# A change to a kernel

A Trainium2 kernel in raw Bass. Each change is traced through the code before it is run; then its result is given, and at the end why.

## The inputs

From the reference program:

~~~python
D_MODEL = 1024
BATCH = 1
SEQ = 256
DEPTH = 1
D_MIX = D_MODEL
ATTN_WIDTH = D_MIX // 2
HGRN_WIDTH = D_MIX - ATTN_WIDTH
ATTN_HEAD_DIM = 64
N_Q_HEADS = ATTN_WIDTH // ATTN_HEAD_DIM
N_KV_HEADS = 2
KV_WIDTH = N_KV_HEADS * ATTN_HEAD_DIM
WINDOW = 128
ATTN_BLOCK = 128
HGRN_HEAD_DIM = 128
N_HGRN_HEADS = HGRN_WIDTH // HGRN_HEAD_DIM
HGRN_CHUNK = 64
N_EXPERTS = 32
TOP_K = 4
D_EXPERT = D_MODEL
SWIGLU_LIMIT = 7.0
SWIGLU_ALPHA = 1.702
LN_EPS = 1e-5
RMS_EPS = 1e-6
DEEPNORM_ALPHA = (2.0 * DEPTH) ** 0.25
DEEPNORM_BETA = (8.0 * DEPTH) ** -0.25
IN_WIDTHS = (ATTN_WIDTH, KV_WIDTH, KV_WIDTH, HGRN_WIDTH, HGRN_WIDTH, HGRN_WIDTH, HGRN_WIDTH, HGRN_WIDTH)
IN_COLS = sum(IN_WIDTHS)
IN_SPLITS = tuple(int(c) for c in np.cumsum(IN_WIDTHS)[:-1])
kernel_name = 'hymba_swa_hgrn2_moe_encoder'
_drawn_inputs = setup_inputs
def setup_inputs(seed: int = 0) -> dict:
    key = jax.random.key(seed)
    ks = jax.random.split(key, 20)
    f32 = jnp.float32
    nrm = lambda k, shape, sc: jax.random.normal(k, shape, f32) * sc
    col_scale = jnp.concatenate([
        jnp.full((w,), sc, f32) for w, sc in zip(
            IN_WIDTHS, (1.0, 1.0, DEEPNORM_BETA, 1.0, DEEPNORM_BETA, 1.0, 1.0, 1.0))])
    return {
        'x': nrm(ks[0], (BATCH, SEQ, D_MODEL), 1.0),
        'emb_ln_g': 1.0 + nrm(ks[1], (D_MODEL,), 0.02),
        'emb_ln_b': nrm(ks[2], (D_MODEL,), 0.02),
        'w_in': nrm(ks[3], (DEPTH, D_MODEL, IN_COLS), D_MODEL ** -0.5) * col_scale,
        'attn_sink': nrm(ks[4], (DEPTH, N_Q_HEADS), 0.5),
        'hgrn_lb_logits': nrm(ks[5], (2, DEPTH + 1, HGRN_WIDTH), 0.1),
        'hgrn_norm_g': 1.0 + nrm(ks[6], (DEPTH, HGRN_WIDTH), 0.02),
        'w_out': nrm(ks[7], (DEPTH, D_MIX, D_MODEL), D_MIX ** -0.5 * DEEPNORM_BETA),
        'ln1_g': 1.0 + nrm(ks[8], (DEPTH, D_MODEL), 0.02),
        'ln1_b': nrm(ks[9], (DEPTH, D_MODEL), 0.02),
        'w_router': nrm(ks[10], (DEPTH, D_MODEL, N_EXPERTS), D_MODEL ** -0.5),
        'b_router': nrm(ks[11], (DEPTH, N_EXPERTS), 0.01),
        'w_up': nrm(ks[12], (DEPTH, N_EXPERTS, D_MODEL, 2 * D_EXPERT), D_MODEL ** -0.5),
        'b_up': nrm(ks[13], (DEPTH, N_EXPERTS, 2 * D_EXPERT), 0.01),
        'w_down': nrm(ks[14], (DEPTH, N_EXPERTS, D_EXPERT, D_MODEL), D_EXPERT ** -0.5 * DEEPNORM_BETA),
        'b_down': nrm(ks[15], (DEPTH, N_EXPERTS, D_MODEL), 0.01),
        'ln2_g': 1.0 + nrm(ks[16], (DEPTH, D_MODEL), 0.02),
        'ln2_b': nrm(ks[17], (DEPTH, D_MODEL), 0.02),
    }
def setup_inputs(seed=0):
    import zlib
    import numpy as np
    out = dict(_drawn_inputs(seed))
    spreads = {}
    factors = {'attn_sink': 4.59,
     'hgrn_norm_g': 4.64,
     'b_router': 2.935,
     'b_up': 8.0,
     'b_down': 8.0,
     'ln2_g': 2.864,
     'ln2_b': 2.874}
    for name, (base, spread) in spreads.items():
        noise = np.random.default_rng([zlib.crc32(name.encode()), seed]).standard_normal(out[name].shape)
        drawn = base * np.exp(spread * noise) if base else spread * noise
        out[name] = __import__('jax').numpy.asarray(drawn.astype(out[name].dtype))
    for name, factor in factors.items():
        out[name] = (out[name] * factor).astype(out[name].dtype)
    return out
~~~

## The kernel

This version passes the check below. Parts that the changes do not touch are left out, as marked.

~~~python
from contextlib import ExitStack
import concourse.bass as bass
from concourse import mybir
F32 = mybir.dt.float32
F32R = mybir.dt.float32r
BF16 = mybir.dt.bfloat16
I32 = mybir.dt.int32
U32 = mybir.dt.uint32
ALU = mybir.AluOpType
ACT = mybir.ActivationFunctionType
AX_X = mybir.AxisListType.X
P = 128
# ... lines 13 to 21 left out
def counted(eng, sem):
    state = {"n": 0}
    def tick(ins):
        state["n"] += 1
        ins.then_inc(sem, 1)
    def settle():
        eng.wait_ge(sem, state["n"])
    def link(ins):
        tick(ins)
        settle()
    return link, tick, settle, state
def encoder_layer(nc, x, emb_ln_g, emb_ln_b, w_in, attn_sink, hgrn_lb_logits, hgrn_norm_g, w_out,
                  ln1_g, ln1_b, w_router, b_router, w_up, b_up, w_down, b_down, ln2_g, ln2_b, out):
    D = x.shape[2]
    KT = D // P
    TT = x.shape[1] // P
# ... lines 38 to 59 left out
    with ExitStack() as ctx:
        def sb(name, shape, dt=F32):
            return ctx.enter_context(nc.sbuf_tensor(name, shape, dt))
        def sem(name):
            return ctx.enter_context(nc.semaphore(name))
        bank = [ctx.enter_context(nc.psum_tensor(f"bank{i}", [P, 512], F32)) for i in range(8)]
        with nc.sbuf_tensor("ring_r", [P, CHUNKS, CW], F32R) as ring_r, \
                nc.sbuf_tensor("wbuf_r", [P, WBUF // 2, 4096], F32R) as wbuf_r, \
                nc.sbuf_tensor("hT_r", [P, KT, TOK], F32R), \
                nc.sbuf_tensor("X_r", [P, TT, D], F32R), \
                nc.sbuf_tensor("tail_r", [P, 4 * NH * TOK + 2 * TT * D], F32R) as tail_r:
# ... lines 71 to 96 left out
        glu, lin, sig = (wbuf[:, 0, o:o + 512] for o in (1536, 3072, 3584))
        act_ = sig
        X = sb("X", [P, TT, D])
# ... lines 100 to 109 left out
        h_high, h_low = (tail_r[:, o:o + KT * TOK].rearrange("p (k n) -> p k n", k=KT) for o in (2 * NH * TOK, 4 * NH * TOK + 2 * D))
        def w_high(u):
            return halves_r[:, 6 + (u - SPLIT[0]) % 4, :]
        def w_low(u):
            return wbuf_r[:, u % WBUF // 2, u % 2 * 2048:(u % 2 + 1) * 2048]
        tail_mem = sb("tail_mem", [P, 4 * NH * TOK + 2 * TT * D])
        lncat = tail_mem[:, 4 * NH * TOK:]
        lnp = lncat[:, 0:2 * D].rearrange("p (i n) -> p i n", i=2)
        ln2p = wbuf[:, 1, 0:2 * D].rearrange("p (i n) -> p i n", i=2)
        kpad = lnp[:, 0, :].rearrange("p (g o n) -> p g o n", g=NG, o=2)
        attT = lncat[:, 2 * D:3 * D].rearrange("p (k n) -> p k n", n=TOK)
        rec = lncat[:, 3 * D:4 * D].rearrange("p (t n) -> p t n", t=TT)
        mixa = tail_mem[:, 0:4 * NH * TOK]
        qhT = mixa[:, 0:1024]
        ih = mixa[:, 3072:4096].rearrange("p (t n) -> p t n", t=TT)
        gz = mixa[:, 2048:3072].rearrange("p (t n) -> p t n", t=TT)
        qaT = mixa[:, 1024:2048].rearrange("p (j n) -> p j n", j=HQ // 2)
        BUFS = CHUNKS + 4
        FIXED = NE - 2
        FIRST_DOUBLE = 6
        va = sb("va", [P, TT, P])
        ident = sb("ident", [P, P])
        ident_a = sb("ident_a", [P, P])
        ones = sb("ones", [P, P])
        below = sb("below", [P, P])
        maskF = sb("maskF", [P, P])
        maskB = sb("maskB", [P, P])
        dist = sb("dist", [P, TT, TOK])
        iota_s = sb("iota_s", [P, 2, SLOTS])
        part = sb("part", [P, 1])
        epsc = sb("epsc", [P, 2])
        warm = sb("warm", [P, 1])
        normg = sb("normg", [P, HW])
        wr = sb("wr", [P, KT, NE])
        br = sb("br", [P, NE])
        sink = sb("sink", [P, HQ])
        rows = sb("rows", [32, P])
        ln1rows = sb("ln1rows", [2 * KT, P])
        embT = sb("embT", [P, 2, KT])
        lnT = sb("lnT", [P, 2, KT])
        gb = sb("gb", [P, 2, NE])
        gmean = sb("gmean", [P, NE])
        lbt = sb("lbt", [P, 2, 2, NH])
        lb = sb("lb", [P, 2, NH])
        oml = sb("oml", [P, 2, NH])
        lbs = sb("lbs", [P, 2, NH])
        lbe = sb("lbe", [P, 2, 2, NH])
        st = sb("st", [P, TT, 2, 6])
        mv = sb("mv", [P, TT, 2])
        rstd = sb("rstd", [P, TT])
        mx = sb("mx", [P, QPG])
        nm, den, es, rden = (sb(n, [P, 2, QPG]) for n in ("nm", "den", "es", "rden"))
        decay = sb("decay", [P, 2, NH * NC])
        ssq = sb("ssq", [P, TT, NH])
        rr = sb("rr", [P, TT, NH])
        lg = sb("lg", [P, TT, NE])
        m8 = sb("m8", [P, TT, 8])
# ... lines 167 to 172 stand in the diff
        gate = sb("gate", [P, TT, NE])
        key = sb("key", [P, TT, NE])
        cnt = sb("cnt", [NE, 8])
        esel = sb("esel", [P, NPASS])
        base = sb("base", [NE, NPASS])
        plan = sb("plan", [1, NPASS + 2], I32)
        xg = dist[:, :, :].rearrange("p t n -> p (t n)")
        wtmp = dist[:, 0, :].rearrange("p (k e) -> p k e", k=KT)
        bsel = sb("bsel", [P, SLOTS], BF16)
        trio = sb("trio", [P, NE])
        putT = sb("putT", [P, TOK])
# ... lines 184 to 190 stand in the diff
                 "y_normed stored dve_step act_step pool_step tail_step").split()
        s = {n: sem(n) for n in names}
        win_in = [sem(f"win_in{i}") for i in range(WBUF)]
        proj_read = [sem(f"proj_read{i}") for i in range(len(GROUPS))]
        job_read = [sem(f"job_read{i}") for i in range(4)]
        chunk_in = [sem(f"chunk_in{i}") for i in range(BUFS)]
        BATCH = [(t, g) for t in range(TT) for g in range(NG)]
        def two(kind, b):
            return [(kind, b, 0), (kind, b, 1)]
        def two_of(name):
            return [("proj", name, 0), ("proj", name, 1)]
        STEPS = [("hT", 0, 0), ("hT", 0, 1), ("first", 0, 0), ("hT", 1, 0), ("hT", 1, 1), ("first", 0, 1), ("first", 1, 0)]
        STEPS += [("first", 1, 1), ("proj", "qa", 1), ("proj", "kv", 0)] + two_of("zf0") + two("score", 0) + two("score", 1)
        STEPS += two_of("zf1") + two("pT", 0) + two("score", 2)
        STEPS += two_of("qh") + two("pT", 1) + two("score", 3)
        STEPS += [("proj", "ih", 0), ("pv", 0, 0), ("proj", "ih", 1)] + two("pT", 2) + two("kpT", 0)
        STEPS += [("proj", "zg", 0)] + two("kpT", 1) + two("aT", 0) + two("aT", 1) + [("lnT", 0, 0)] + two("pT", 3)
        STEPS += [("proj", "zg", 1), ("pv", 1, 0), ("kv", 0, 0), ("kv", 1, 0)]
        STEPS += [("kv", 0, 1), ("kv", 1, 1), ("mix", 1, (0, 0)), ("kv", 0, 2), ("kv", 1, 2), ("mix", 1, (0, 1)), ("gsum", 0, 0)]
        STEPS += [("o", 0, 0), ("mix", 0, (0, 0)), ("mix", 0, (0, 1)), ("catT", 2, 0), ("o", 1, 0)]
        STEPS += [("mix", 0, (1, 0)), ("catT", 3, 0), ("mix", 0, (1, 1)), ("mix", 1, (1, 0)), ("mix", 1, (1, 1))]
        STEPS += two("x1T", 0) + two("x1T", 1) + two("logit", 0) + two("logit", 1)
        jobs = [x for x in STEPS if x[0] not in ("first", "proj", "mix", "logit")]
        J = {j: n for n, j in enumerate(jobs)}
        def job_is_done(eng, j):
            eng.wait_ge(s["job_done"], J[j] + 1)
        def job_is_read(eng, j):
            eng.wait_ge(job_read[J[j] % 4], J[j] // 4 + 1)
        def job_bank(j):
            return bank[J[j] % 4]
        def read(ins, j):
            ins.then_inc(job_read[J[j] % 4], 1)
        rank_bank = (bank[1], bank[6])
        def proj_bank(name, i):
            return bank[4 + 2 * (GI[name] % 2) + i]
        def kpt(d):
            return hg[d]["Dl"].rearrange("p (t n) -> p t n", t=TT)
        def a_of(d):
            return hg[d]["A"][:, 0:TT * NH * HG_CHUNK].rearrange("p (t h n) -> p t h n", t=TT, h=NH)
        def unit_is_done(eng, name, half=1):
            eng.wait_ge(s["proj_done"], UI[name, half if (name, 1) in UI else 0] + 1)
        def tiles_of(ap, c):
            return ap.rearrange("p (h c n) -> p c h n", h=2, c=2)[:, c]
        def pair(name, c):
            return proj_bank(name, c)[:, :].rearrange("p (h n) -> p h n", h=2)
        def chunk_of(d, i):
            return i if d == 0 else NC - 1 - i
        w_in_v = w_in[0].rearrange("(k p) n -> p k n", p=P)
        w_out_v = w_out[0].rearrange("(k p) n -> p k n", p=P)
        up_v = w_up[0].rearrange("e (j p a) n -> e j p (a n)", p=P, a=4)
        dn_v = w_down[0].rearrange("e (p a) n -> e p (a n)", p=P)
        x_v = x[0].rearrange("(t p) n -> p t n", p=P)
        out_v = out[0].rearrange("(t p) n -> p t n", p=P)
        block = ctx.enter_context(nc.Block())
        ring8, wbuf8 = (m[:, :, :].rearrange("p c n -> p (c n)") for m in (ring, wbuf))
        def buffer(n, units=1):
# ... lines 247 to 293 left out
        def _(sp):
            for t in range(TT):
                sp.dma_start(X[:, t, :], x_v[:, t, :]).then_inc(s[f"x_in{t}"], 16)
# ... lines 297 to 337 left out
            sp.wait_ge(s["mix_done"], 2 * TT)
            load_chunk(sp, 7)
            sp.wait_ge(s["job_done"], J["catT", 3, 0] + 1)
            sp.wait_ge(s["x1_ready"], 2 * TT)
# ... lines 342 to 353 left out
            for i, v in enumerate((ln2_g, ln2_b)):
                sp.dma_start(ln2p[:, i, :], v[0].partition_broadcast(P)).then_inc(s["ln2_in"], 16)
# ... lines 356 to 368 left out
            for t in range(TT):
                for n in range(2):
                    w = slice(n * D // 2, (n + 1) * D // 2)
                    sp.wait_ge(s["y_normed"], 2 * t + n + 1)
                    sp.dma_start(out_v[:, t, w], X[:, t, w]).then_inc(s["stored"], 16)
            sp.wait_ge(s["stored"], 16 * 2 * TT)
        @block.gpsimd
        def _(pool):
# ... lines 377 to 379 left out
            const(g.memset(epsc[:, 0:1], LN_EPS))
            const(g.memset(epsc[:, 1:2], RMS_EPS))
# ... lines 382 to 414 left out
        def _(act):
            a = nc.scalar
            link, tick, settle, _ = counted(act, s["act_step"])
# ... lines 418 to 420 left out
            def ln_std(n, t):
                act.wait_ge(s["var_ready"], 2 * n + t + 1)
                a.activation(rstd[:, t:t + 1], mv[:, t, 1:2], ACT.Sqrt, bias=epsc[:, 0:1]).then_inc(s["std_ready"], 1)
            def preload(f):
                link(a.activation(warm[:, :], epsc[:, 0:1], f))
# ... lines 426 to 430 left out
            preload(ACT.Sqrt)
            ln_std(0, 0)
            act.wait_ge(s["hT_params"], 1)
            for t in range(TT):
                if t == 1:
                    ln_std(0, 1)
                job_is_done(act, ("hT", t, 0))
                for k in range(4):
                    ins = a.activation(hT[:, k, t * P:(t + 1) * P], job_bank(("hT", t, 0))[:, k * P:(k + 1) * P],
                                       ACT.Identity, bias=embT[:, 1, k:k + 1], scale=embT[:, 0, k:k + 1])
                    if k < 3:
                        tick(ins)
                    if k == 2:
                        settle()
                read(ins, ("hT", t, 0))
            def high(u):
# ... lines 447 to 449 left out
                a.copy(w_high(u), w_raw(u)).then_inc(s["w_high_ready"], 1)
            high(1)
            for i in range(2):
                for t in range(TT):
                    job_is_read(act, ("hT", t, i))
                a.copy(h_high[:, 4 * i:4 * i + 4, :], hT[:, 4 * i:4 * i + 4, :]).then_inc(s["h_high_ready"], 1)
# ... lines 456 to 462 left out
            for i, g in enumerate((ln1_g, ln1_b)):
                act.dma_start(ln1rows[i * KT:(i + 1) * KT, :], g[0].rearrange("(k p) -> k p", p=P)).then_inc(s["ln1rows_in"], 16)
            act.wait_ge(s["lbm_ready"], 1)
            a.activation(lbe[:, :, :, :], lbe[:, :, :, :], ACT.Exp).then_inc(s["lb_exp"], 1)
            def sig_gate(d):
                name = f"zf{d}"
                unit_is_done(act, name)
                tick(a.activation(tiles_of(hg[d]["k"], 0), pair(name, 0), ACT.Sigmoid))
# ... lines 471 to 474 left out
            def exps(d):
                act.wait_ge(s["exps_in"], 2 * d + 1)
                a.activation(hg[d]["qrel"], hg[d]["A"], ACT.Exp).then_inc(s["k_ready"], 1)
                a.activation(hg[d]["krel"], hg[d]["A"], ACT.Exp, scale=-1.0).then_inc(s["k_ready"], 1)
# ... lines 479 to 481 left out
            def probs(b):
                act.wait_ge(s["mx_ready"], b + 1)
                for j in range(QPG):
                    sc = score[b % 2][:, j * TOK:(j + 1) * TOK]
                    tick(a.activation(sc, sc, ACT.Exp, bias=nm[:, b % 2, j:j + 1], scale=DH ** -0.5,
                                      accum_out=den[:, b % 2, j:j + 1]))
                settle()
# ... lines 489 to 514 left out
            tick(a.copy(tiles_of(q4, 0), pair("qa", 0)))
# ... lines 516 to 542 left out
            preload(ACT.Sqrt)
            for t in range(TT):
                job_is_done(act, ("o", t, 0))
                for h in range(NH):
                    w = slice(h * P, (h + 1) * P)
                    ins = a.activation(scanm[:, t * HW + h * P:t * HW + (h + 1) * P], job_bank(("o", t, 0))[:, w], ACT.Square,
                                       accum_out=ssq[:, t, h:h + 1])
                    tick(ins)
                settle()
                a.activation(rr[:, t, :], ssq[:, t, :], ACT.Sqrt, bias=epsc[:, 1:2], scale=1.0 / P).then_inc(s["rms_std"], 1)
# ... lines 553 to 556 left out
            ln_std(1, 0)
            turned("x1T", 0, 0)
            turned("x1T", 0, 1)
            turned("x1T", 1, 0)
            turned("x1T", 1, 1)
            ln_std(1, 1)
            preload(ACT.Exp)
            act.wait_ge(s["top_ready"], 1)
            for t in range(TT):
                a.activation(g4[:, t, :], m8[:, t, 0:TOPK], ACT.Exp, bias=nm0[:, t:t + 1],
                             accum_out=gs[:, t:t + 1]).then_inc(s["g4_ready"], 1)
            def tokens_out(p):
                act.wait_ge(s["gath_done"], p + 1)
                a.copy(xg, bank[0][:, :]).then_inc(s["xg_ready"], 1)
            def tokens_in(p):
                act.wait_ge(s["xT_ps"], p + 1)
                a.copy(xT.rearrange("p (c i) s -> p i c s", c=2),
                       bank[1][:, :].rearrange("p (i c s) -> p i c s", i=4, c=2)).then_inc(s["xT_ready"], 1)
            def activated(p):
                for n in range(2):
                    act.wait_ge(s["glu_ready"], 2 * p + n + 1)
                    w = slice(n * 256, n * 256 + 256)
                    a.activation(sig[:, w], glu[:, w], ACT.Sigmoid, scale=SIG_ALPHA).then_inc(s["sig_ready"], 1)
            def summed(used, b=2):
                act.wait_ge(s["chunk_used"], used)
                a.copy(ysb, bank[b][:, :]).then_inc(s["y_ready"], 1)
            def act_turned(p):
                act.wait_ge(s["actT_ps"], p + 1)
                a.copy(actT, bank[3][:, :]).then_inc(s["actT_ready"], 1)
            def gates_turned(p, b=2):
                act.wait_ge(s["put_ps"], p + 2)
                a.copy(putT[:, :], bank[b][:, 0:TOK]).then_inc(s["put_ready"], 1)
            def expert_pass(p):
                activated(p)
                summed(p * CHUNKS + used(down_at(-1, DNC - 1)))
                tokens_out(p + 1)
                act_turned(p)
                tokens_in(p + 1)
                gates_turned(p)
            tokens_out(0)
            tokens_in(0)
            preload(ACT.Sigmoid)
            act.wait_ge(s["plan_ready"], 3)
            act.wait_ge(s["bias_in"], 32)
            act.sem_inc(s["put_ready"], 1)
            act.sem_inc(s["y_ready"], 1)
            last_pass = act.value_load(plan[0:1, NPASS + 1:NPASS + 2], min_val=NE - 1, max_val=NPASS - 2)
            activated(0)
            gates_turned(0)
            tokens_out(1)
            act_turned(0)
            tokens_in(1)
            with act.Fori(1, last_pass) as p:
                expert_pass(p)
            activated(last_pass)
            preload(ACT.Sqrt)
            summed(last_pass * CHUNKS + used(down_at(-1, DNC - 1)))
# ... lines 614 to 621 stand in the diff
            link, tick, settle, vstate = counted(dve, s["dve_step"])
            def norm_stats(src, t):
                for h in range(2):
                    tick(v.bn_stats(st[:, t, h, :], src[:, t, h * 512:(h + 1) * 512]))
                settle()
                v.bn_aggr(mv[:, t, :], st[:, t, :, :]).then_inc(s["var_ready"], 1)
            def turned(kind, t, i):
                job_is_done(dve, (kind, t, i))
                read(v.tensor_copy(hT[:, 4 * i:4 * i + 4, t * P:(t + 1) * P],
                                   job_bank((kind, t, i))[:, :].rearrange("p (k n) -> p k n", k=4)), (kind, t, i))
            def centred(t):
                dve.wait_ge(s["std_ready"], t + 1)
                link(v.reciprocal(rstd[:, t:t + 1], rstd[:, t:t + 1]))
                v.tensor_scalar(X[:, t, :], X[:, t, :], mv[:, t, 0:1], rstd[:, t:t + 1], ALU.subtract,
                                ALU.mult).then_inc(s["h_ready"], 1)
            def scaled_out(t):
                job_is_done(dve, ("hT", t, 1))
                for k in range(4):
                    ins = v.tensor_scalar(hT[:, 4 + k, t * P:(t + 1) * P], job_bank(("hT", t, 1))[:, k * P:(k + 1) * P],
                                          embT[:, 0, 4 + k:5 + k], embT[:, 1, 4 + k:5 + k], ALU.mult, ALU.add)
                    if k < 3:
                        tick(ins)
                    if k == 2:
                        settle()
                read(ins, ("hT", t, 1))
            dve.wait_ge(s["x_in0"], 16)
            norm_stats(X, 0)
            centred(0)
            dve.wait_ge(s["lb_ps"], 1)
            v.tensor_copy(embT[:, :, :], bank[7][:, 16:32].rearrange("p (m k) -> p m k", m=2)).then_inc(s["hT_params"], 1)
            dve.wait_ge(s["x_in1"], 16)
            norm_stats(X, 1)
            dve.wait_ge(s["hT_params"], 1)
            scaled_out(0)
            centred(1)
            tick(v.tensor_copy(lbt[:, :, :, :], bank[7][:, 0:16].rearrange("p (d i h) -> p d i h", d=2, i=2)))
            settle()
            scaled_out(1)
            def low(u):
                dve.wait_ge(s["w_high_ready"], u - SPLIT[0] + 1)
                v.tensor_tensor(w_low(u), w_raw(u), w_high(u).bitcast(F32), ALU.subtract).then_inc(s["w_low_ready"], 1)
            low(1)
            for i in range(2):
                dve.wait_ge(s["h_high_ready"], i + 1)
                for t in range(TT):
                    job_is_read(dve, ("hT", t, i))
                k4 = slice(4 * i, 4 * i + 4)
                v.tensor_tensor(h_low[:, k4, :], hT[:, k4, :], h_high[:, k4, :].bitcast(F32),
                                ALU.subtract).then_inc(s["h_low_ready"], 1)
            low(2)
            def embedded(t):
                link(v.tensor_tensor(X[:, t, :], X[:, t, :], lnp[:, 0, :], ALU.mult))
                link(v.tensor_tensor(X[:, t, :], X[:, t, :], lnp[:, 1, :], ALU.add))
            link(v.tensor_tensor(lbs[:, :, :], lbt[:, :, 0, :], lbt[:, :, 1, :], ALU.max))
            v.tensor_tensor(lbe[:, :, :, :], lbt[:, :, :, :],
                            lbs[:, :, :].unsqueeze(2).broadcast_to([P, 2, 2, NH]), ALU.subtract).then_inc(s["lbm_ready"], 1)
            dve.wait_ge(s["consts"], CONSTS)
            link(v.tensor_tensor(trio[:, :], ident[:, 0:NE], ident[:, NE:2 * NE], ALU.add))
            link(v.tensor_tensor(trio[:, :], trio[:, :], ident[:, 2 * NE:3 * NE], ALU.add))
# ... lines 681 to 687 left out
            link(v.tensor_tensor(lbs[:, :, :], lbe[:, :, 0, :], lbe[:, :, 1, :], ALU.add))
            link(v.reciprocal(lbs[:, :, :], lbs[:, :, :]))
            link(v.tensor_tensor(lb[:, :, :], lbe[:, :, 0, :], lbs[:, :, :], ALU.mult))
            link(v.tensor_scalar(oml[:, :, :], lb[:, :, :], -1.0, 1.0, ALU.mult, ALU.add))
# ... lines 692 to 694 left out
            for g in range(NG):
                for o in range(2):
                    tick(v.tensor_copy(kpad[o * DH:(o + 1) * DH, g, o, :], proj_bank("kv", 0)[g * DH:(g + 1) * DH, 0:TOK]))
            tick(v.tensor_copy(va[:, :, :], proj_bank("kv", 1)[:, 0:TOK].rearrange("p (t n) -> p t n", t=TT)))
            settle()
# ... lines 700 to 702 left out
            def bias_rest(r, n):
                dve.wait_ge(s["bup_split"], 2 * n - 1)
                v.tensor_tensor(braw[r, :], braw[r, :], bsplit16[r, :], ALU.subtract).then_inc(s["bias_left"], 1)
            def cseq(ap):
                return ap.rearrange("p (c n) -> p c n", n=HG_CHUNK)
            def gates(d):
                dve.wait_ge(proj_read[GI[f"zf{d}"]], 1)
                B = hg[d]
                for h in range(NH):
                    w = slice(h * TOK, (h + 1) * TOK)
                    tick(v.tensor_scalar(B["qe"][:, w], B["k"][:, w], oml[:, d, h:h + 1], lb[:, d, h:h + 1], ALU.mult, ALU.add))
                settle()
                v.tensor_scalar(B["k"], B["qe"], -1.0, 1.0, ALU.mult, ALU.add).then_inc(s["logf_ready"], 1)
            def rescaled(d):
# ... lines 717 to 719 left out
                link(v.tensor_tensor_scan(B["C"][:, way], scanm, B["C"][:, way], 0.0, ALU.mult, ALU.add))
# ... lines 721 to 723 left out
                v.tensor_tensor(cseq(B["A"]), C3, C3[:, :, ref:ref + 1].broadcast_to(shape),
                                ALU.subtract).then_inc(s["exps_in"], 1)
                v.tensor_tensor(cseq(B["Dl"]), C3[:, :, last:last + 1].broadcast_to(shape), C3,
                                ALU.subtract).then_inc(s["exps_in"], 1)
            def q_in():
                unit_is_done(dve, "qh")
                tick(v.tensor_copy(tiles_of(qhT, 0), pair("qh", 0)))
                tick(v.tensor_copy(tiles_of(qhT, 1), pair("qh", 1)))
                settle()
                dve.sem_inc(proj_read[GI["qh"]], 1)
            def scaled(d):
# ... lines 735 to 737 left out
                tick(v.tensor_copy(decay[:, d, :], cseq(B["qe"])[:, :, last]))
# ... lines 739 to 741 left out
                tick(v.memset(a_of(d), 0.0))
                settle()
                v.tensor_tensor(B["qe"], B["qe"], qhT, ALU.mult).then_inc(s["S_ready"], 1)
            def scores(b):
# ... lines 746 to 748 left out
                for h in range(2):
                    job_is_done(dve, ("score", b, h))
                    for q in range(2):
                        head = g * QPG + 2 * q + h
                        slope = 2.0 ** (-8.0 * (head + 1) / HQ)
                        ins = v.scalar_tensor_tensor(
                            out=score[b % 2][:, (2 * q + h) * TOK:(2 * q + h + 1) * TOK], in0=dist[:, t, :],
                            scalar=slope * DH ** 0.5, in1=job_bank(("score", b, h))[:, q * TOK:(q + 1) * TOK],
                            op0=ALU.mult, op1=ALU.add)
                        if q == 0:
                            tick(ins)
                    read(ins, ("score", b, h))
                settle()
# ... lines 762 to 766 left out
                link(v.tensor_tensor(es[:, b % 2, :], sink[:, g * QPG:(g + 1) * QPG], mx[:, :], ALU.subtract))
                v.tensor_scalar(nm[:, b % 2, :], mx[:, :], -1.0, None, ALU.mult).then_inc(s["mx_ready"], 1)
            def shared(b):
                dve.wait_ge(s["prob_ready"], b + 1)
                link(v.tensor_tensor(den[:, b % 2, :], den[:, b % 2, :], es[:, b % 2, :], ALU.add))
# ... lines 772 to 782 left out
            def states(d, i):
# ... lines 784 to 787 left out
                else:
                    job_is_read(dve, ("kv", d, i - 1))
                    for h in range(NH):
                        w = slice(h * P, (h + 1) * P)
                        ins = v.scalar_tensor_tensor(out=S(d, i)[:, w], in0=S(d, i - 1)[:, w],
                                                     scalar=decay[:, d, h * NC + c:h * NC + c + 1], in1=ps[:, w],
                                                     op0=ALU.mult, op1=ALU.add)
                        if h < NH - 1:
                            tick(ins)
# ... lines 797 to 813 left out
            tick(v.tensor_copy(ih[:, 0, :], proj_bank("ih", 0)[:, :]))
# ... lines 815 to 826 left out
            tick(v.tensor_reduce(gb[:, 1, :], wtmp.rearrange("p k e -> p e k"), AX_X, ALU.add))
            link(v.tensor_tensor(wr[:, :, :], wr[:, :, :], each(0), ALU.mult))
            link(v.tensor_reduce(gb[:, 0, :], wr[:, :, :].rearrange("p k e -> p e k"), AX_X, ALU.add))
            dve.sem_inc(s["gsum_in"], 1)
# ... lines 831 to 843 left out
            tick(v.tensor_tensor(br[:, :], gsum[:, NE:2 * NE], br[:, :], ALU.add))
            link(v.tensor_scalar(gmean[:, :], gsum[:, 0:NE], 1.0 / D, None, ALU.mult))
            dve.sem_inc(job_read[J["gsum", 0, 0] % 4], 1)
            v.tensor_tensor(wr[:, :, :], wr[:, :, :], gmean[:, :].unsqueeze(1).broadcast_to([P, KT, NE]),
                            ALU.subtract).then_inc(s["router_in"], 1)
            for t in range(TT):
                dve.wait_ge(s["rms_std"], t + 1)
                link(v.reciprocal(rr[:, t, :], rr[:, t, :]))
                for h in range(NH):
                    tick(v.scalar_tensor_tensor(
# ... lines 854 to 856 left out
                settle()
# ... lines 858 to 862 left out
            def summed(t, n):
                dve.wait_ge(s["mix_done"], 2 * t + n + 1)
                w = slice(n * 512, n * 512 + 512)
                v.scalar_tensor_tensor(out=X[:, t, w], in0=X[:, t, w], scalar=DEEP_ALPHA, in1=bank[4 + 2 * t + n][:, :],
                                       op0=ALU.mult, op1=ALU.add).then_inc(s["pre_ready"], 1)
                dve.wait_ge(s["pre_ready"], 2 * t + n + 1)
                tick(v.bn_stats(st[:, t, n, :], X[:, t, w]))
            def spread(t):
                settle()
                v.bn_aggr(mv[:, t, :], st[:, t, :, :]).then_inc(s["var_ready"], 1)
                dve.wait_ge(s["var_ready"], TT + t + 1)
            aside = wbuf[:, 0, 3072:4096]
            def centred_on(t, n):
# ... lines 876 to 878 left out
                tick(v.scalar_tensor_tensor(out=aside[:, w] if t == 0 else X[:, t, w], in0=X[:, t, w], scalar=mv[:, t, 0:1],
                                            in1=lnp[:, 0, w], op0=ALU.subtract, op1=ALU.mult))
            def inverted(t):
                dve.wait_ge(s["std_ready"], TT + t + 1)
                link(v.reciprocal(rstd[:, t:t + 1], rstd[:, t:t + 1]))
            def normed(t, n):
# ... lines 885 to 887 left out
                v.scalar_tensor_tensor(out=X[:, t, w], in0=aside[:, w] if t == 0 else X[:, t, w], scalar=rstd[:, t:t + 1],
                                       in1=lnp[:, 1, w], op0=ALU.mult, op1=ALU.add).then_inc(s["x1_ready"], 1)
            def logits(t):
                dve.wait_ge(s["logit_done"], t + 1)
                link(v.scalar_tensor_tensor(out=lg[:, t, :], in0=bank[4 + t][:, 0:NE], scalar=rstd[:, t:t + 1], in1=br[:, :],
                                            op0=ALU.mult, op1=ALU.add))
# ... lines 894 to 898 left out
                v.tensor_reduce(mask[:, t, :], hot[:, 0, t, :, :].rearrange("p j e -> p e j"), AX_X,
                                ALU.add).then_inc(s["mask_ready"], 1)
            def keys(t):
                dve.wait_ge(s["rank_done"], t + 1)
                dve.wait_ge(s["mask_ready"], t + 1)
                link(v.scalar_tensor_tensor(out=key[:, t, :], in0=rank_bank[t][:, 0:NE],
                                            scalar=NOT_HERE, in1=mask[:, t, :], op0=ALU.add, op1=ALU.mult))
                v.tensor_scalar(key[:, t, :], key[:, t, :], -NOT_HERE, None, ALU.add).then_inc(s["key_ready"], 1)
# ... lines 907 to 916 left out
            settle()
# ... lines 918 to 928 left out
            settle()
# ... lines 930 to 933 left out
            for t in range(TT):
                tick(v.tensor_scalar(nm0[:, t:t + 1], m8[:, t, 0:1], -1.0, None, ALU.mult))
            settle()
            dve.sem_inc(s["top_ready"], 1)
            four = [P, TT, TOPK, NE]
            dve.wait_ge(s["g4_ready"], TT)
            link(v.reciprocal(gs[:, :], gs[:, :]))
            link(v.tensor_tensor(g4[:, :, :], g4[:, :, :], gs[:, :].unsqueeze(2).broadcast_to([P, TT, TOPK]), ALU.mult))
            for t in range(TT):
                tick(v.tensor_tensor(hot[:, 1, t, :, :], hot[:, 0, t, :, :],
                                     g4[:, t, :].unsqueeze(2).broadcast_to([P, TOPK, NE]), ALU.mult))
            settle()
            v.tensor_reduce(gate[:, :, :], hot[:, 1, :, :, :].rearrange("p t j e -> p t e j"), AX_X,
                            ALU.add).then_inc(s["gate_ready"], 1)
            link(v.tensor_copy(cnt[:, 0:1], bank[7][0:NE, 0:1]))
            for i in range(1, TOK // SLOTS):
                tick(v.tensor_scalar(cnt[:, i:i + 1], cnt[:, 0:1], float(SLOTS * i + 1), None, ALU.is_ge))
            settle()
            v.tensor_reduce(cnt[:, 4:5], cnt[:, 1:4], AX_X, ALU.add).then_inc(s["ex_ready"], 1)
            dve.wait_ge(s["route_done"], 1)
            tick(v.tensor_copy(keyT, bank[5][0:NE, 0:TOK]))
            for c in range(2):
                tick(v.tensor_copy(putT[c * SLOTS:c * SLOTS + NE, :], bank[5][0:NE, TOK:2 * TOK]))
            link(v.tensor_scalar(cnt[:, 5:6], bank[7][0:NE, 1:2], float(NE), None, ALU.add))
            link(v.tensor_scalar(dlt[:, 0, :], iota_s[0:NE, 0, 0:NPASS], cnt[:, 5:6], None, ALU.subtract))
            link(v.tensor_scalar(dlt[:, 1, :], dlt[:, 0, :], 0.0, None, ALU.is_ge))
            link(v.scalar_tensor_tensor(out=dlt[:, 2, :], in0=dlt[:, 0, :], scalar=cnt[:, 4:5], in1=dlt[:, 1, :],
                                        op0=ALU.is_lt, op1=ALU.mult))
            link(v.tensor_scalar(dlt[:, 0, :], dlt[:, 0, :], 1.0, -float(SLOTS), ALU.add, ALU.mult))
            tick(v.tensor_tensor(base[:, :], dlt[:, 0, :], dlt[:, 2, :], ALU.mult))
            for i in range(3):
                tick(v.tensor_copy(esel[i * NE:(i + 1) * NE, NE:NPASS], dlt[:, 2, NE:NPASS]))
            tick(v.tensor_copy(esel[:, 0:NE], trio[:, :]))
            settle()
            dve.sem_inc(s["sel_ready"], 1)
            tick(v.tensor_scalar(ident_a[:, :], ident[:, :], DEEP_ALPHA, None, ALU.mult))
            dve.wait_ge(s["plan_ps"], 1)
            v.tensor_copy(plan[0:1, 0:NPASS], bank[4][0:1, 0:NPASS]).then_inc(s["plan_ready"], 1)
            v.tensor_scalar(plan[0:1, NPASS:NPASS + 1], bank[4][0:1, NPASS:NPASS + 1], float(NE), None,
                            ALU.add).then_inc(s["plan_ready"], 1)
            v.tensor_scalar(plan[0:1, NPASS + 1:NPASS + 2], bank[4][0:1, NPASS:NPASS + 1], float(NE - 1), None,
                            ALU.add).then_inc(s["plan_ready"], 1)
            tick(v.tensor_copy(keyp[:, :, :], bank[6][:, 128:128 + TT * NPASS].rearrange("p (t n) -> p t n", t=TT)))
            tick(v.tensor_copy(gatep[:, :, :], bank[6][:, 256:256 + TT * NPASS].rearrange("p (t n) -> p t n", t=TT)))
            settle()
            dve.sem_inc(s["plan_read"], 1)
            done = vstate["n"]
            def expert_pass(p, here, following, first=False, last=False):
                dve.wait_ge(s["put_ps"], p + 1)
                for t in range(TT):
                    v.tensor_scalar(gpick[:, t, :], iota_s[:, :, :].rearrange("p a n -> p (a n)"),
                                    keyp[:, t, here], gatep[:, t, here],
                                    ALU.is_equal, ALU.mult).then_inc(s["picked"], 1)
                dve.wait_ge(s["gath_done"], p + 1)
                dve.wait_ge(s["chunk_used"], used(up_at(0, 0)) if first else p * CHUNKS + used(up_at(1, 0)) - CHUNKS)
                for t in range(0 if last else TT):
                    v.tensor_scalar(pick[:, t, :], iota_s[:, 0, :], keyp[:, t, following], None,
                                    ALU.is_equal).then_inc(s["picked"], 1)
                if not last:
                    v.tensor_copy(bsel[:, :], esel[:, following].broadcast_to([P, SLOTS])).then_inc(s["picked"], 1)
                for n in range(2):
                    dve.wait_ge(s["chunk_used"], used(up_at(0, UPC - 1)) if first else p * CHUNKS + used(up_at(1, UPC - 1)) - CHUNKS)
                    pair = bank[n][:, :].rearrange("p (f two) -> p f two", two=2)
                    w = slice(n * 256, n * 256 + 256)
                    v.tensor_scalar(glu[:, w], pair[:, :, 0], LIMIT, None, ALU.min).then_inc(s["glu_ready"], 1)
                    v.tensor_scalar(lin[:, w], pair[:, :, 1], LIMIT, -LIMIT, ALU.min, ALU.max).then_inc(s["lin_ready"], 1)
                for n in range(2):
                    w = slice(n * 256, n * 256 + 256)
                    dve.wait_ge(s["lin_ready"], 2 * p + n + 1)
                    dve.wait_ge(s["glu_ready"], 2 * p + n + 1)
                    v.scalar_tensor_tensor(out=lin[:, w], in0=lin[:, w], scalar=1.0, in1=glu[:, w],
                                           op0=ALU.add, op1=ALU.mult).then_inc(s["dve_step"], 1)
                    dve.wait_ge(s["dve_step"], done + 2 * p + n + 1)
                    dve.wait_ge(s["sig_ready"], 2 * p + n + 1)
                    v.tensor_tensor(act_[:, w], lin[:, w], sig[:, w], ALU.mult).then_inc(s["act_ready"], 1)
            dve.wait_ge(s["plan_ready"], 3)
            expert_pass(0, slice(0, 1), slice(1, 2), first=True)
            last_pass = dve.value_load(plan[0:1, NPASS + 1:NPASS + 2], min_val=NE - 1, max_val=NPASS - 2)
            with dve.Fori(1, last_pass) as p:
                expert_pass(p, bass.ds(p, 1), bass.ds(p + 1, 1))
# ... lines 1014 to 1031 stand in the diff
                for n in range(2):
                    w = slice(n * 512, n * 512 + 512)
                    v.scalar_tensor_tensor(out=X[:, t, w], in0=X[:, t, w], scalar=rstd[:, t:t + 1],
                                           in1=ln2p[:, 1, w], op0=ALU.mult, op1=ALU.add).then_inc(s["y_normed"], 1)
        @block.tensor
        def _(pe):
            mm = nc.tensor.matmul
            tr = nc.tensor.transpose
            pe.wait_ge(s["consts"], IDENT_CONSTS)
            def turn(b, src, tiles):
                for n, (t, k) in enumerate(tiles):
                    ins = tr(b[:, n * P:(n + 1) * P], src[:, t, k * P:(k + 1) * P], ident[:, :])
                return ins
            def keep_warm(b, n):
                for _ in range(n):
                    mm(b[:, 0:P], ident[:, :], ident[:, :], start=True, stop=True)
            WARM = {("hT", 0, 0): (9, 3)}
            def project(name, half):
                u, g = UI[name, half], GI[name]
                if half == 0 and g == 1:
                    pe.wait_ge(s["lbm_ready"], 1)
                if half == 0 and g >= 2:
                    pe.wait_ge(proj_read[g - 2], 1)
                w = w_raw(u).rearrange("p (k n) -> p k n", k=KT)
                pe.wait_ge(win_in[u % WBUF], 16 * (u // WBUF + 1))
                def products(outs, columns=True):
                    for k in range(KT):
                        for out, wc, hc in outs:
                            ops = (w[:, k, wc], hT[:, k, hc])
                            ins = mm(out, *(ops if columns else ops[::-1]), start=(k == 0), stop=(k == KT - 1))
                    return ins
                def rounded(outs, columns=True):
                    high, low = (x.rearrange("p (k n) -> p k n", k=KT) for x in (w_high(u), w_low(u)))
                    for i, (wp, hp) in enumerate(((high, h_high), (low, h_high), (high, h_low))):
                        if i == 0:
                            pe.wait_ge(s["w_high_ready"], u - SPLIT[0] + 1)
                            pe.wait_ge(s["h_high_ready"], 2)
                        elif i == 1:
                            pe.wait_ge(s["w_low_ready"], u - SPLIT[0] + 1)
                        else:
                            pe.wait_ge(s["h_low_ready"], 2)
                        for k in range(KT):
                            for out, wc, hc in outs:
                                ops = (wp[:, k, wc], hp[:, k, hc])
                                ins = mm(out, *(ops if columns else ops[::-1]), start=(i == 0 and k == 0),
                                         stop=(i == 2 and k == KT - 1))
                    return ins
                if u in SPLIT:
                    products = rounded
                tiles = [slice(i * P, (i + 1) * P) for i in range(2)]
                side_by = slice(half * 256, half * 256 + 256)
                if name in ("zf0", "zf1", "qh", "qa"):
                    ins = products([(proj_bank(name, c)[:, side_by], tiles[c], slice(0, TOK)) for c in range(2)])
                elif name == "kv":
                    products([(proj_bank(name, 0)[:, 0:TOK], tiles[0], slice(0, TOK))])
                    for t in range(TT):
# ... lines 1088 to 1103 left out
            def mix_out(t, part_, n):
# ... lines 1105 to 1113 left out
                for k in range(4 * part_, 4 * part_ + 4):
                    ins = mm(bank[4 + 2 * t + n][:, :], (attT if part_ == 0 else hT)[:, k, t * P:(t + 1) * P],
                             wbuf[:, 1 + k // 4, (k % 4) * D + n * 512:(k % 4) * D + (n + 1) * 512],
                             start=(k == 0), stop=(k == KT - 1))
                if part_ == 1:
                    ins.then_inc(s["mix_done"], 1)
# ... lines 1120 to 1162 left out
            for step in STEPS:
# ... lines 1164 to 1173 left out
                if kind == "logit":
                    pe.wait_ge(s["router_in"], 1)
# ... lines 1176 to 1179 left out
                    if i == 1:
                        ins.then_inc(s["logit_done"], 1)
# ... lines 1182 to 1194 left out
                if kind == "hT":
                    pe.wait_ge(s["h_ready"], d + 1)
                    ins = turn(b, X, [(d, 4 * i + k) for k in range(4)])
                elif kind == "x1T":
                    pe.wait_ge(s["pre_ready"], 2 * d + i + 1)
                    ins = turn(b, X, [(d, 4 * i + k) for k in range(4)])
# ... lines 1201 to 1241 left out
                elif kind == "lnT":
                    pe.wait_ge(s["ln1rows_in"], 32)
                    ins = tr(b[:, 0:2 * KT], ln1rows[:, :], ident[0:2 * KT, 0:2 * KT])
                elif kind == "gsum":
                    pe.wait_ge(s["gsum_in"], 1)
# ... lines 1247 to 1254 left out
            for t in range(TT):
                keep_warm(bank[0], (7, 9)[t])
                pe.wait_ge(s["mask_ready"], t + 1)
# ... lines 1258 to 1262 left out
            def places():
                pe.wait_ge(s["gate_ready"], 1)
# ... lines 1265 to 1279 left out
            def gather(first=False):
                for t in range(TT):
                    if first:
                        pe.wait_ge(s["picked"], t + 1)
                    for c in range(2):
                        if first:
                            pe.wait_ge(s["x1_ready"], (2, 2, 3, 4)[2 * t + c])
                        ins = mm(bank[0][c * SLOTS:(c + 1) * SLOTS, :], pick[:, t, :], X[:, t, c * 512:(c + 1) * 512],
                                 start=(t == 0), stop=(t == TT - 1))
                ins.then_inc(s["gath_done"], 1)
            def gather_turned(p):
                pe.wait_ge(s["xg_ready"], p + 1)
                for i in range(4):
                    ins = tr(bank[1][:, i * P:(i + 1) * P], xg[:, i::4], ident[:, :])
                ins.then_inc(s["xT_ps"], 1)
            def scatter(start=False, last=False):
                for q in range(4):
                    r = slice((q % 2) * SLOTS, (q % 2 + 1) * SLOTS)
                    ins = mm(bank[4 + q][:, :], putT[r, (q // 2) * P:(q // 2 + 1) * P], ysb[r, :], start=start, stop=last)
                    if last:
                        ins.then_inc(s["scat_done"], 1)
            def residual():
                for q in range(4):
                    mm(bank[4 + q][:, :], ident_a[:, :], X[:, q // 2, (q % 2) * 512:(q % 2 + 1) * 512], start=False, stop=False)
# ... lines 1304 to 1371 left out
            def down(p, last=False, turning=None):
# ... lines 1373 to 1375 left out
                for i in range(DNC):
# ... lines 1377 to 1379 left out
                    for a in range(4):
# ... lines 1381 to 1386 left out
                        for c in range(2):
                            ins = mm(bank[1 if last else 2][c * SLOTS:(c + 1) * SLOTS, :], actT[:, at:at + SLOTS],
                                     wk[:, a * D + c * 512:a * D + (c + 1) * 512],
# ... lines 1390 to 1452 left out
~~~

## The check

Each version is built for the chip and then run in the instruction-level simulator with its race detector on. The run must end, and the outputs must be finite and agree with the reference within bounds. A version can fail by a data race, a semaphore race, a deadlock, NaN or inf, wrong values, a read of memory that it has not written, or a refusal by the build. The simulator fills memory that was never written with NaN and refuses most reads of bytes that still belong to an earlier tile.

## Change 1, to the kernel above

~~~diff
--- before.py
+++ after.py
@@ -167,6 +167,9 @@
         i8 = sb("i8", [P, TT, 8], U32)
         i8f = sb("i8f", [P, TT, 8])
         nm0 = sb("nm0", [P, TT])
+        tot = sb("tot", [P, 2, 2])
+        tot2 = sb("tot2", [P, 2])
+        negm = sb("negm", [P, 1])
         g4 = sb("g4", [P, TT, TOPK])
         gs = sb("gs", [P, TT])
         mask = sb("mask", [P, TT, NE])
@@ -184,7 +187,7 @@
         names = ("x_in0 x_in1 emb_in rows_in ln1_in ln2_in par_in "
                  "wout_in bias_in braw_in bias_left bup_split bup_in zeroed consts h_ready lb_ps proj_done job_done logf_ready logf_in exps_in "
                  "k_ready var_ready std_ready zg_sig mx_ready prob_ready prob_shared rec_cat rms_std mix_half "
-                 "mix_done hT_params h_high_ready h_low_ready w_high_ready w_low_ready ln1rows_in gsum_in router_in pre_ready x1_ready logit_done top_ready g4_ready mask_ready gate_ready "
+                 "mean_ready mix_done hT_params h_high_ready h_low_ready w_high_ready w_low_ready ln1rows_in gsum_in router_in pre_ready x1_ready logit_done top_ready g4_ready mask_ready gate_ready "
                  "rank_done ex_ready route_done key_ready sel_ready plan_ps plan_ready lbm_ready lb_exp "
                  "kpT_ready aT_ready S_ready chunk_used picked put_ps gath_done xg_ready xT_ps actT_ps "
                  "half_in last_in scat_done plan_read put_ready xT_ready actT_ready y_ready glu_ready lin_ready sig_ready act_ready "
@@ -614,8 +617,18 @@
             act_turned(last_pass)
             gates_turned(last_pass, b=0)
             summed(last_pass * CHUNKS + used(down_at(-1, DNC - 1)) + DNC, b=1)
-            for t in range(TT):
-                ln_std(2, t)
+            def totalled(f, m, **how):
+                for n in range(2):
+                    act.wait_ge(s["scat_done"], 3 + n)
+                    tick(a.activation((xg, glu)[n], bank[6 + n][:, :], f, accum_out=tot[:, m, n:n + 1], **how))
+                settle()
+                link(a.activation(tot2[:, m:m + 1], tot[:, m, 0:1], ACT.Identity, bias=tot[:, m, 1:2]))
+            totalled(ACT.Identity, 0)
+            a.activation(negm[:, :], tot2[:, 0:1], ACT.Identity, scale=-1.0 / D).then_inc(s["mean_ready"], 1)
+            ln_std(2, 0)
+            act.wait_ge(s["mean_ready"], 1)
+            totalled(ACT.Square, 1, bias=negm[:, 0:1])
+            a.activation(rstd[:, 1:2], tot2[:, 1:2], ACT.Sqrt, bias=epsc[:, 0:1], scale=1.0 / D).then_inc(s["std_ready"], 1)
         @block.vector
         def _(dve):
             v = nc.vector
@@ -1014,18 +1027,22 @@
             expert_pass(last_pass, bass.ds(last_pass, 1), None, last=True)
             _, t3, s3, _ = counted(dve, s["tail_step"])
             dve.wait_ge(s["ln2_in"], 32)
+            for n in range(2):
+                dve.wait_ge(s["scat_done"], n + 1)
+                t3(v.bn_stats(st[:, 0, n, :], bank[4 + n][:, :]))
+            s3()
+            v.bn_aggr(mv[:, 0, :], st[:, 0, :, :]).then_inc(s["var_ready"], 1)
             for t in range(TT):
-                for n in range(2):
-                    dve.wait_ge(s["scat_done"], 2 * t + n + 1)
-                    t3(v.bn_stats(st[:, t, n, :], bank[4 + 2 * t + n][:, :]))
-                s3()
-                v.bn_aggr(mv[:, t, :], st[:, t, :, :]).then_inc(s["var_ready"], 1)
-            for t in range(TT):
-                dve.wait_ge(s["var_ready"], 2 * TT + t + 1)
+                if t == 0:
+                    dve.wait_ge(s["var_ready"], 2 * TT + 1)
+                else:
+                    dve.wait_ge(s["mean_ready"], 1)
+                    dve.wait_ge(s["scat_done"], 2 * TT)
                 for n in range(2):
                     w = slice(n * 512, n * 512 + 512)
-                    t3(v.scalar_tensor_tensor(out=X[:, t, w], in0=bank[4 + 2 * t + n][:, :], scalar=mv[:, t, 0:1],
-                                              in1=ln2p[:, 0, w], op0=ALU.subtract, op1=ALU.mult))
+                    t3(v.scalar_tensor_tensor(out=X[:, t, w], in0=bank[4 + 2 * t + n][:, :],
+                                              scalar=negm[:, 0:1] if t else mv[:, t, 0:1], in1=ln2p[:, 0, w],
+                                              op0=ALU.add if t else ALU.subtract, op1=ALU.mult))
                 dve.wait_ge(s["std_ready"], 2 * TT + t + 1)
                 t3(v.reciprocal(rstd[:, t:t + 1], rstd[:, t:t + 1]))
                 s3()
~~~

### Trace

1. Hunks in order.
 - Hunk 1 adds SBUF tensors `tot` [P,2,2], `tot2` [P,2] and `negm` [P,1], 28 bytes a partition before any padding.
 - Hunk 2 adds the semaphore `mean_ready`.
 - Hunk 3 (ACT tail) replaces two `ln_std(2, t)` calls with `totalled(Identity)`, a write of `negm`, `ln_std(2, 0)`, `totalled(Square)` and a direct Sqrt into `rstd[:, 1:2]`. It reads banks 6 and 7 twice and writes `xg` and `glu` as dumps.
 - Hunk 4 (DVE tail) keeps bn_stats for banks 4 and 5 only. The t=1 centring now takes `negm` with `ALU.add`, behind waits on `mean_ready` and `scat_done`.

2. Space and names. Three small tensors give negligible growth, and the total cannot be formed from the printed lines. `mean_ready` joins the list that feeds `s`, so the name resolves. Its one increment is on the `negm` activation, and both waits ask for 1.

3. Does `var_ready` still reach its waits? It gets 2 from `norm_stats`, 2 from `spread`, and now 1 from the tail, so 5. `ln_std(2, 0)` waits 2*2+0+1 = 5, and DVE waits 2*TT+1 = 5. The old waits for 6 are gone with `ln_std(2, 1)` and the old loop. The counts meet.

4. Does `std_ready` reach 6? Four increments come from `ln_std` with n=0 and 1, the fifth from `ln_std(2, 0)`, and the sixth from the Sqrt into `rstd[:, 1:2]`. DVE waits 2*TT+t+1 = 5 and then 6. All are on ACT, whose queue is strict FIFO, and the sixth follows several settles after the fifth. Value 5 therefore means column 0 is written.

5. Is there a cycle? ACT needs `scat_done` 3 and 4 (PE), then `var_ready` 5. DVE gives `var_ready` 5 after `scat_done` 2 with no wait on ACT's tail. DVE then waits `std_ready` 5, `mean_ready` 1 and `std_ready` 6, all of which ACT gives without needing `y_normed`. PE's last scatter issues four increments, one per q with `last`. Its own waits there are in lines left out, but ACT's `summed(..., b=1)` and `gates_turned(last_pass, b=0)` stand before `totalled` as before, so PE still gets `ysb` and `putT`. There is no hang.

6. ACT chain. The Identity ticks for n=0 and 1 write `tot[:, 0, 0:1]` and `tot[:, 0, 1:2]`; `settle()` follows. `link` computes `tot2[:, 0] = tot[.,0,0] + tot[.,0,1]` and waits. `negm` is then -sum/1024. `act.wait_ge(s["mean_ready"], 1)` stands before Square takes `bias=negm[:, 0:1]`. After the second settle and link, `tot2[:, 1:2]` goes to Sqrt with scale 1/D and epsilon as bias. Every pointer operand on ACT is thus read behind a completed write. The `act_step` count stays static, because the printed loop body uses only other semaphores.

7. Does `accum_out` start fresh? `probs` writes `den[:, b % 2, ...]` afresh for batches that share a slot, with no memset in the printed lines there, and `gs` likewise has no printed clear. Each new `tot` column is written once in any case. That use rests on the same overwrite form.

8. Dump buffers. `xg` is `dist` as [P, 512]; `glu` is `wbuf[:, 0, 1536:2048]`, also 512 wide, matching a bank. Who could still read `xg`? PE's `gather_turned`, which ends in `xT_ps`; ACT waited on it in `tokens_in(p + 1)` during the last trip. Who could still read `glu`? ACT's Sigmoid, earlier on its queue and complete before DVE's `sig_ready` product, and DVE's `in1=glu[:, w]`, complete at its `dve_step` wait before `act_ready`. ACT's `act_turned(last_pass)` waits for the transposes of that activation; PE's wait on `act_ready` is in lines left out. No printed reader follows. The Square dumps rewrite the same bytes only after the first settle, so write follows completed write.

9. `rstd[:, 1:2]` and `mv`. The earlier readers of `rstd` column 1 are `normed(1, n)`, which end in `x1_ready`, long before through `gather` and `gath_done`. `mv[:, 1, :]` is no longer read in the tail. DVE's reciprocal on column 1 waits `std_ready` 6.

10. DVE t=0 now writes `X[:, 0, w]` after `scat_done` 2, where the old first loop had waited for 4. Is X still being read? `residual()` reads X for banks 4 to 7 with `start=False, stop=False`, so it contributes before the closing scatter with `stop`; the exact call is left out. The Trainium skill states that matmuls start and complete in program order, so the q=1 increment covers earlier matmuls. The later scatter matmuls read `putT` and `ysb`, not X. For t=1 DVE itself waits `scat_done` 4.

11. PSUM. While DVE reads banks 4 and 5, PE may write 6 and 7: different banks. ACT reads 6 after `scat_done` 3 while PE writes 7: different banks again, and bank 7 waits for 4.

12. Banks 6 and 7 at t=1: can DVE's centring overlap ACT's Square? DVE waits `mean_ready` 1, which comes before Square, and the wait for `std_ready` 6 stands after the bank reads. So no semaphore separates the two readers. They only read, so values have no conflicting write. The Trainium skill does say that two engines reading one bank and quadrant at once collide on the chip, so this is a real hazard if they coincide.

13. Do they coincide? Between `std_ready` 5 and its bank 6 read, DVE does a reciprocal, `s3()`, and two 512-wide SBUF operations at 1 element a cycle: by (N+151)/0.96 about 690 ns each, near 1.4 µs or more. From the same point ACT does Square on 6 and then on 7, about (172+512)/1.2 = 570 ns each, near 1.15 µs or somewhat more with pointer bias and accumulation. Bank 6 is released well before DVE arrives. DVE then holds bank 6 about 0.6 µs before taking 7, by which time ACT is done. The overlap is unordered yet improbable in time, so the danger is not met on the estimated schedule.

14. Values. t=1: (x + negm)*g, then times 1/std plus b, equals the old (x - mean)*g form. The variance is the mean of squared deviations, matching bn_aggr's use within rounding. Identity, Square and Sqrt follow `preload(ACT.Sqrt)` earlier in the kernel too. In `scalar_tensor_tensor` only one tensor input is in PSUM (`ln2p` is SBUF), and the scalar is [P,1] in fp32.

15. Weighing: counts, values and write orderings close. The riskiest access is DVE's t=1 read of banks 6 and 7 beside ACT's Square. It is read against read, and the work after `std_ready` 5 keeps it later in the estimate, without a semaphore. A strict bank check over unordered reads would give B; the forecast is a pass.

Verdict before the run: it passes the check (chance of passing: 71 in 100).

### Result

The version failed with a data race.

~~~text
PsumBankConflict: PSUM bank conflict (core 0): DVE READ(bank6) and the earlier Activation READ(bank6) both use PSUM bank 6, partitions 0-31, and nothing orders them: the earlier instruction is Activation instruction #339 and engine DVE is only synchronized with Activation instructions through #338.
Prior Instruction I-800 : ACT Activation wait:S[scat_done]>=3 out=[dt.float32@dist_set:[[512, 128], [1, 512]], dt.float32@tot_set+2:[[4, 128], [1, 1]]] in=[dt.float32@bank6_set:[[512, 128], [1, 512]], dt.float32@negm_set:[[1, 128], [1, 1]], 1, 0] func=ActivationFunctionType.Square  update:S[act_step]++1
Current Instruction I-1474 : DVE TensorScalarPtr wait:S[scat_done]>=4 out=[dt.float32@X_set+1024:[[2048, 128], [1, 512]]] in=[dt.float32@bank6_set:[[512, 128], [1, 512]], dt.float32@negm_set:[[1, 128], [1, 1]], dt.float32@wbuf_set+4096:[[12288, 128], [1, 512]]] op0=AluOpType.add reverse0=False op1=AluOpType.mult reverse1=False apply_transpose=False is_tensor_scalar_addr=False is_scalar_tensor_tensor=True is_tensor_tensor_scan=False negate_second_output=False  update:S[tail_step]++1
~~~

## Trying a fix

Step 12 found it: `mean_ready` and `std_ready` 5 precede ACT's Square, so DVE's I-1474 is synchronized only through #338, while Square I-800 is #339 on bank6. Bank 7 has the same gap. DVE needs `std_ready` 6 before both reads; that increment follows both settled Squares.

~~~diff
--- before.py
+++ after.py
@@ -1038,4 +1038,5 @@
                 else:
                     dve.wait_ge(s["mean_ready"], 1)
+                    dve.wait_ge(s["std_ready"], 2 * TT + 2)
                     dve.wait_ge(s["scat_done"], 2 * TT)
                 for n in range(2):
~~~

The sixth `std_ready` increment sits on ACT's last Sqrt, after `settle()` and the link, so both Squares are complete before DVE reads banks 6 and 7. ACT reaches it with only `scat_done`, `var_ready` 5 and its own counts, so no cycle forms, and no count or space changes. The later wait for 6 becomes redundant. What remains is a fault hidden behind the first one, in the last stores or the values of the t=1 rows. Chance of passing: 91 in 100.

The patched version passed the check.

The run confirms that waiting for `std_ready` 6 orders DVE's t=1 reads after ACT's Squares, and that no further fault shows in this check; the patched version was not run on a chip. It is a cure. It gives up the overlap of the t=1 centring with the bank 7 Square and the final Sqrt, and leaves the kept `mean_ready` wait redundant. The printed lines show no other place to mend.

## Why change 1 failed

The rule comes from the PSUM page of the Trainium skill: two engines must not use one bank and quadrant at once, reads against reads included. Before the change, the printed tail read banks 6 and 7 only from DVE, whose own queue order was enough.

On a chip, coinciding reads raise error 1004 and return wrong data. Whether they coincide depends on timing, not run.

The trace in hindsight. Step 12 found the exact pair and its missing semaphore. Step 13 then dismissed it: "The overlap is unordered yet improbable in time". Estimated durations were taken as a substitute for an order. The stated check runs a race detector, and the printed waits already showed that none of DVE's gates came after the Squares; no timing was needed. Step 15 even said a strict check "would give B" and still forecast a pass.

Step 9 also left out a reader: `logits(1)` takes `rstd` column 1 as its scalar. Its `link` completes it on DVE before the later `x1_ready` increments of `normed(1, n)`, so nothing failed there.

To carry over. When a change moves part of a PSUM bank's reading to another engine, find for each pair of accesses by two different engines to one bank and quadrant, reads against reads included, a wait whose increment comes after the earlier access of the pair has completed. An estimate of durations does not replace that wait.
